# A change to a kernel

A Trainium2 kernel in raw Bass. Each change is traced through the code before it is run; then its result is given, and at the end why.

## The inputs

From the reference program:

~~~python
D_MODEL = 1024
BATCH = 1
SEQ = 2048
DEPTH = 1
GRID_W = 64
Q_BLOCK = 128
ROPE_THETA = 10000.0
EPS = 1e-6
D_MIX = D_MODEL
A_HEAD_DIM = 64
A_WIDTH = D_MIX // 2
A_HEADS = A_WIDTH // A_HEAD_DIM
A_KV_HEADS = 2
B_WIDTH = D_MIX - A_WIDTH
B_V_HEAD_DIM = 128
B_HEADS = B_WIDTH // B_V_HEAD_DIM
B_NOPE_DIM = 64
B_ROPE_DIM = 32
B_QK_DIM = B_NOPE_DIM + B_ROPE_DIM
B_Q_RANK = 384
B_KV_RANK = 256
_SIZES = (
    A_WIDTH,
    A_KV_HEADS * A_HEAD_DIM,
    A_KV_HEADS * A_HEAD_DIM,
    A_WIDTH,
    B_Q_RANK,
    B_KV_RANK,
    B_ROPE_DIM,
    B_WIDTH,
)
N_IN = int(sum(_SIZES))
_SPLITS = tuple(int(v) for v in np.cumsum(_SIZES)[:-1])
kernel_name = "hybrid_gqa_mla_parallel_groups"
_drawn_inputs = setup_inputs
def setup_inputs(seed: int = 0) -> dict:
    key = jax.random.key(seed)
    ks = jax.random.split(key, 16)
    f32 = jnp.float32
    def w(k, shape, fan_in):
        return jax.random.normal(k, shape, f32) * (fan_in ** -0.5)
    def gain(k, shape):
        return 1.0 + 0.02 * jax.random.normal(k, shape, f32)
    return {
        "x": jax.random.normal(ks[0], (BATCH, SEQ, D_MODEL), f32),
        "norm_in": gain(ks[1], (DEPTH, D_MODEL)),
        "w_in": w(ks[2], (DEPTH, D_MODEL, N_IN), D_MODEL),
        "a_q_norm": gain(ks[3], (DEPTH, A_HEAD_DIM)),
        "a_k_norm": gain(ks[4], (DEPTH, A_HEAD_DIM)),
        "b_cq_norm": gain(ks[5], (DEPTH, B_Q_RANK)),
        "b_ckv_norm": gain(ks[6], (DEPTH, B_KV_RANK)),
        "w_uq": w(ks[7], (DEPTH, B_Q_RANK, B_HEADS * B_QK_DIM), B_Q_RANK),
        "w_ukv": w(ks[8], (DEPTH, B_KV_RANK, B_HEADS * (B_NOPE_DIM + B_V_HEAD_DIM)), B_KV_RANK),
        "b_q_norm": gain(ks[9], (DEPTH, B_QK_DIM)),
        "b_k_norm": gain(ks[10], (DEPTH, B_QK_DIM)),
        "w_out": w(ks[11], (DEPTH, D_MIX, D_MODEL), D_MIX),
    }
def setup_inputs(seed=0):
    import zlib
    import numpy as np
    out = dict(_drawn_inputs(seed))
    spreads = {}
    factors = {'norm_in': 8.0,
     'a_q_norm': 8.0,
     'a_k_norm': 8.0,
     'b_cq_norm': 8.0,
     'b_ckv_norm': 8.0,
     'b_q_norm': 8.0,
     'b_k_norm': 8.0}
    for name, (base, spread) in spreads.items():
        noise = np.random.default_rng([zlib.crc32(name.encode()), seed]).standard_normal(out[name].shape)
        drawn = base * np.exp(spread * noise) if base else spread * noise
        out[name] = __import__('jax').numpy.asarray(drawn.astype(out[name].dtype))
    for name, factor in factors.items():
        out[name] = (out[name] * factor).astype(out[name].dtype)
    return out
~~~

## The kernel

This version passes the check below. Parts that the changes do not touch are left out, as marked.

~~~python
from contextlib import ExitStack
import numpy as np
import concourse.bass as bass
from concourse import mybir
F32 = mybir.dt.float32
F16 = mybir.dt.float16
ALU = mybir.AluOpType
ACT = mybir.ActivationFunctionType
AX = mybir.AxisListType.X
P = 128
SEQ, D = 2048, 1024
EPS = 1e-6
GRID_W, THETA = 64, 10000.0
HA, GA, DA = 8, 2, 64
# ... lines 15 to 19 left out
TILES = SEQ // P
PAIRS = TILES // 2
QB = 512
NQ = SEQ // QB
QT = QB // P
# ... lines 25 to 29 left out
ONE = 64.0
# ... lines 31 to 44 left out
class Early:
    def __init__(self, region):
# ... lines 47 to 49 left out
        self.ka_hl = [part(g * SEQ, SEQ) for g in range(GA)]
        self.ka_up = [part((GA + g) * SEQ, SEQ) for g in range(GA)]
        self.qa_hh = [part(2 * GA * SEQ + g * QB, QB) for g in range(GA)]
        self.qa_ml = [part(2 * GA * SEQ + (GA + g) * QB, QB) for g in range(GA)]
WS = 64.0
class Output:
    def __init__(self, nc, ctx, region, kept):
        sb = lambda n, s, d=F32: ctx.enter_context(nc.sbuf_tensor("out_" + n, s, d))
        sem = lambda n: ctx.enter_context(nc.semaphore("out_" + n))
        self.w_raw = sb("w_raw", [P, QB])
        self.w_new = sb("w_new", [P, 2, QB], F16)
        rows = lambda n: kept[:, n:n + 2 * D].bitcast(F32)
        split = lambda w: w.rearrange("p (s k c) -> p s k c", s=2, k=KT)
        self.w = [split(kept[:, 0:8 * D]), split(sb("w_right", [P, 8 * D], F16)[:, :])]
# ... lines 64 to 90 left out
def load_g(eng, o, t, h, G):
    eng.dma_start(o.gt[:, h, :], G[t]).then_inc(o.s_g[h], 16)
def load_y(eng, o, t, h, YA, YB):
    for g in range(GA):
        eng.dma_start(o.ya[:, h, g * 4:g * 4 + 4, :], YA[g].rearrange("h t p d -> t p h d")[t]).then_inc(o.s_y[h], 16)
    eng.dma_start(o.yb[:, h], YB.rearrange("h t p d -> t p h d")[t]).then_inc(o.s_y[h], 16)
# ... lines 97 to 99 left out
class Handover:
    def __init__(self, nc, ctx):
        sb = lambda n, s, d=F32: ctx.enter_context(nc.sbuf_tensor("hand_" + n, s, d))
        sem = lambda n: ctx.enter_context(nc.semaphore("hand_" + n))
        self.kept = sb("kept", [P, 2 * NCH * 2 * P + 2 * NZP + 2 * NZ], F16)
# ... lines 105 to 109 left out
        self.ident = sb("ident", [P, P], F16)
        self.part = sb("part", [P, 3, 2 * QSTEPS])
        self.rowmax = sb("rowmax", [P, QT])
        self.mpair = sb("mpair", [P, 3, 2, QT], F16)
        self.mx = ctx.enter_context(nc.psum_tensor("hand_mx", [P, 2, QB], F32))
# ... lines 115 to 128 left out
        self.s_mx = sem("max_pair")
        self.s_red = sem("max_pair_reduced")
        self.s_md = sem("max_chain")
        self.s_mr = [sem(f"max_rows{p}") for p in range(3)]
# ... lines 133 to 138 left out
def z_moves(zT, zhl, h, c0, c1, quadrants):
    halves, turned = zhl.rearrange("p (s c q t) -> p s c q t", s=2, c=NCH, q=4), zT.rearrange("p (s c) t -> p s c t", s=2)
    for g, d in moves(quadrants):
        end = min(c1, 5) if d == 3 else c1
        cols = slice(P * h + 32 * g, P * h + 32 * g + 32)
        yield turned[32 * d:32 * d + 32, :, c0:end, cols], halves[32 * g:32 * g + 32, :, c0:end, d, :]
def first_max_pair(pe, hand, early, n):
# ... lines 146 to 149 left out
    else:
        pe.wait_ge(hand.s_red, n)
    if n == EARLY_MAX:
        pe.wait_ge(hand.s_kst, PAIRS * KST)
    queries = slice(c // 2, QB, QT)
    for x in range(2):
        k0 = (c % 2 * 2 + x) * QB
        rows, k = (slice(0, 64), early.ka_hl[g]) if x == 0 else (slice(64, 128), early.ka_up[g])
        mm = pe.matmul(hand.mx[:, x, :], early.qa_hh[g][rows, queries], k[rows, k0:k0 + QB], start=True, stop=True)
    mm.then_inc(hand.s_mx, 1)
def first_reduce(dve, hand, n):
    g, c = FIRST_MAX[n]
    dve.wait_ge(hand.s_mx, n + 1)
    dve.tensor_reduce(hand.part[:, g, 2 * c:2 * c + 2], hand.mx[:, :, :], AX, ALU.max).then_inc(hand.s_red, 1)
def phase1(nc, early, hand, x, x_cols, w_in, w_uq, w_ukv, g_in, g_cq, g_ckv, g_heads, trig, eye, RS, QA, QBd, KBd, VA, VB, G):
    with ExitStack() as ctx:
        sb = lambda n, s, d=F32: ctx.enter_context(nc.sbuf_tensor("p1_" + n, s, d))
        ps = lambda n, s, d=F32: ctx.enter_context(nc.psum_tensor("p1_" + n, s, d))
        sem = lambda n: ctx.enter_context(nc.semaphore("p1_" + n))
        w_hi = sb("w_hi", [P, KT, NIN], F16)
        w_lo = sb("w_lo", [P, KT, NIN], F16)
        w_raw = early.raw
        uq_hi = sb("uq_hi", [P, 3, HB * DB], F16)
        uq_lo = sb("uq_lo", [P, 3, HB * DB], F16)
        ukv_hi = sb("ukv_hi", [P, 2, HB * (NOPE + DVB)], F16)
        ukv_lo = sb("ukv_lo", [P, 2, HB * (NOPE + DVB)], F16)
# ... lines 176 to 187 left out
        xT = sb("xT", [P, 2, 2, KT, P], F16)
        cq32 = sb("cq32", [P, 2, RQ])
        ckv32 = sb("ckv32", [P, 2, RKV + ROPE])
        lat_hi = sb("lat_hi", [P, RQ + RKV], F16)
        lat_lo = sb("lat_lo", [P, RQ + RKV], F16)
        latT = sb("latT", [P, 10, P], F16)
# ... lines 194 to 199 left out
        zk = junk[:, 640:768].bitcast(F16)
        ksq = junk[:, 768:896]
        va32 = sb("va32", [P, GA * DA])
        vb32 = sb("vb32", [P, HB, DVB])
        va = sb("va", [P, GA, 2 * DA + 1], F16)
        vb = sb("vb", [P, HB, 2 * DVB + 1], F16)
# ... lines 206 to 208 left out
        zk14 = junk[:, 896:1024].bitcast(F16)
        ident = hand.ident
        ring = [ps(f"ring{i}", [P, 512]) for i in range(3)]
        turned_hi = ps("turned_hi", [P, 8, P], F16)
        turned_lo = ps("turned_lo", [P, 8, P], F16)
# ... lines 214 to 216 left out
        s_const = sem("latent_gains_loaded")
# ... lines 218 to 312 left out
        def half(n, b):
            m = (depth[n] + 1) // 2
            return slice(0, m) if b == 0 else slice(m, depth[n])
        def loop(eng, first_pair, body):
            first_pair()
            with eng.Fori(1, PAIRS - 2) as i:
# ... lines 319 to 323 left out
        def keep_k(eng, pr, sem_k):
            for g in range(GA):
                rows = slice(64 * g, 64 * g + 64)
                for c, dsts in ((4, (early.ka_hl[g][0:64, :], early.ka_up[g][64:128, :])), (NCH + 4, (early.ka_hl[g][64:128, :],))):
                    for dst in dsts:
                        eng.dma_start(dst.rearrange("r (pr t) -> r pr t", pr=PAIRS)[:, pr, :], zT[rows, c, :]).then_inc(sem_k, 16)
        block = ctx.enter_context(nc.Block())
        @block.sync
        def _(sp):
# ... lines 333 to 339 left out
            def load_w(n):
                raw, src, gain, hi, lo = pieces[n]
# ... lines 342 to 345 left out
                for b in range(2):
                    sp.dma_start(raw[:, half(n, b), :], src[:, half(n, b), :]).then_inc(s_w[slots[n]][b], 16)
# ... lines 348 to 354 left out
            def first_pair():
# ... lines 356 to 363 left out
                sp.dma_start(gcq[:, :], g_cq.rearrange("l (k p) -> (l p) k", p=P), allow_slow_non_contiguous=True).then_inc(s_const, 16)
                sp.dma_start(gckv[:, :], g_ckv.rearrange("l (k p) -> (l p) k", p=P), allow_slow_non_contiguous=True).then_inc(s_const, 16)
# ... lines 366 to 414 left out
            def first_q():
                for g in range(GA):
                    for s, dsts in ((0, (early.qa_hh[g][0:64, :], early.qa_hh[g][64:128, :])), (1, (early.qa_ml[g][64:128, :],))):
                        src = QA[s].rearrange("(g h) (q two) r t -> g (h q) r two t", g=GA, two=2)[g, 0]
                        for dst in dsts:
                            sp.dma_start(dst.rearrange("r (two t) -> r two t", two=2), src).then_inc(s_q0, 16)
            def store_z(pr):
                keep_k(sp, pr, s_kst)
                for s in range(2):
                    for h2 in range(2):
                        rows = slice(64 * h2, 64 * h2 + 64)
                        sp.dma_start(QA[s].rearrange("(c h) pr r t -> h pr r c t", h=2)[h2, pr],
# ... lines 427 to 434 left out
            sp.wait_ge(s_fill, 2 * GA)
            sp.wait_ge(hand.s_md, 3)
            for r in range(2):
                sp.dma_start(early.qa_ml[0][r:r + 1, :], hand.mpair[:, 0, r, :]).then_inc(hand.s_mr[0], 16)
            store_g(T15)
        def spread_rstd(eng, t):
            eng.wait_ge(s_dx, t + 1)
            eng.dma_start(RS[t], stat[:, t % 2, 2:3]).then_inc(s_rs, 16)
            eng.wait_ge(s_rs, t * 16 - 16)
            if t > 3:
                eng.wait_ge(s_xs, t - 1)
            eng.dma_start(rsb[:, t % 2, :], RS[t].partition_broadcast(P)).then_inc(s_rsb[t % 2], 16)
        @block.gpsimd
        def _(pool):
# ... lines 449 to 455 left out
            for g in range(GA):
                pool.memset(early.ka_up[g][0:64, :], ONE).then_inc(s_fill, 1)
                pool.memset(early.qa_ml[g][0:64, :], 0.0).then_inc(s_fill, 1)
            for t in range(3, TILES):
                spread_rstd(pool, t)
        @block.scalar
        def _(act):
            def x_stat(t, h):
                st = stat[:, h, :]
                act.wait_ge(s_x, t * 16 + 16)
                act.activation(junk[:, 0:D], xin[:, :], ACT.Square, accum_out=st[:, 0:1]).then_inc(s_ax, 1)
# ... lines 467 to 469 left out
                act.activation(st[:, 1:2], st[:, 0:1], ACT.Sqrt, bias=eps[:, :], scale=1.0 / D).then_inc(s_ax, 1)
# ... lines 471 to 475 left out
            def evac(t, name, cols, *pairs, func=ACT.Copy):
                act.wait_ge(s_proj, turn(t, name) + 1)
                for dst, src in pairs:
                    last = act.activation(dst, src(ring[bank(t, name)][:, cols]), func)
# ... lines 480 to 489 left out
            def z_move(t, h, pr, c0=0, c1=NCH, quadrants=(2, 3)):
# ... lines 491 to 495 left out
                for dst, src in z_moves(zT, zhl, h, c0, c1, quadrants):
                    last = act.activation(dst, src, ACT.Copy)
# ... lines 498 to 502 left out
            def gate(t, name):
                if name == "ag" and not zero(t):
                    act.wait_ge(s_gst, t * 16)
                evac(t, name, slice(0, 512), (g32[:, 0:512] if name == "ag" else g32[:, 512:], whole),
                     func=ACT.Silu if early_x(t) else ACT.Copy)
            def split_hi(n, b):
                raw, src, gain, hi, lo = pieces[n]
# ... lines 510 to 515 left out
            def cq_out(t, h):
                if not early_x(t):
                    act.wait_ge(s_dlat, t * 2 - 2)
                evac(t, "cq", slice(0, RQ), (cq32[:, h, :], whole))
            def ckv_out(t, h):
                evac(t, "ckv", slice(0, RKV + ROPE), (ckv32[:, h, :], whole))
# ... lines 522 to 536 left out
            def aq_out(t, h):
                evac(t, "aq", slice(0, 512), (R[h][:, 0:512], whole))
            def akv_out(t, h):
                if not zero(t):
                    act.wait_ge(s_vlo, t)
                evac(t, "akv", slice(0, 256), (R[h][:, CAK:CBQ], lambda r: r[:, 0:128]), (va32[:, :], lambda r: r[:, 128:256]))
            def up_out(t, h):
                kb = R[h][:, CBK:NZ].rearrange("p (h d) -> p h d", d=DB)
                act.activation(kb[:, :, NOPE:DB], ckv32[:, h, RKV:RKV + ROPE].unsqueeze(1).to_broadcast([P, HB, ROPE]), ACT.Copy)
                evac(t, "uq", slice(0, 384), (R[h][:, CBQ:CBK], whole))
                for n in range(2):
                    heads = lambda r: r.rearrange("p (h d) -> p h d", d=NOPE + DVB)
                    evac(t, f"ukv{n}", slice(0, 384), (vb32[:, 2 * n:2 * n + 2, :], lambda r: heads(r)[:, :, NOPE:]),
# ... lines 550 to 588 left out
            def first_pair():
# ... lines 590 to 601 left out
                act.wait_ge(s_const, 32)
# ... lines 603 to 689 left out
        @block.vector
        def _(dve):
# ... lines 692 to 713 left out
            def z_move(t, h, pr, c0=0, c1=NCH, quadrants=(0, 1)):
# ... lines 715 to 718 left out
                for dst, src in z_moves(zT, zhl, h, c0, c1, quadrants):
                    last = dve.tensor_copy(dst, src)
# ... lines 721 to 732 left out
            def split_lo(n, b):
                raw, src, gain, hi, lo = pieces[n]
# ... lines 735 to 862 left out
            def last_k_chain():
                rk = R[1][:, CAK:CBQ].rearrange("p (h d) -> p h d", d=DA)
                parts, tr = ((rk, T2[:, CAK:CBQ].rearrange("p (h d) -> p h d", d=DA), GA, 0, 64),), trg[:, 1, :]
                dve.wait_ge(s_kdev, 1)
                refine(((8, 10, DA),), s_kc, 0)
                dve.tensor_tensor(rk, rk, rstat[:, 2, 8:10].unsqueeze(2).to_broadcast([P, GA, DA]), ALU.mult).then_inc(s_kc, 1)
# ... lines 869 to 880 left out
            def first_rows():
                dve.wait_ge(hand.s_red, len(FIRST_MAX))
                dve.tensor_reduce(hand.rowmax[:, :], hand.part[:, 0, :].rearrange("p (j k) -> p j k", k=4), AX, ALU.max).then_inc(hand.s_md, 1)
                dve.wait_ge(hand.s_md, 1)
                dve.tensor_scalar(hand.mpair[:, 0, 0, :], hand.rowmax[:, :], -1.0 / ONE, None, ALU.mult).then_inc(hand.s_md, 1)
                dve.wait_ge(hand.s_md, 2)
                dve.scalar_tensor_tensor(out=hand.mpair[:, 0, 1, :], in0=hand.rowmax[:, :], scalar=-1.0 / ONE,
                                         in1=hand.mpair[:, 0, 0, :], op0=ALU.mult, op1=ALU.subtract).then_inc(hand.s_md, 1)
            def first_pair():
# ... lines 890 to 900 left out
                dve.wait_ge(s_const, 32)
# ... lines 902 to 980 left out
        @block.tensor
        def _(pe):
# ... lines 983 to 985 left out
            def project(t, name, w, piece, steps, new, n_max={}):
# ... lines 987 to 989 left out
                for k, terms in enumerate(steps):
                    if new:
# ... lines 992 to 998 left out
            def proj_in(t, h, name, new, n_max={}):
                c0, w = PROJ[name]
                cols = slice(c0, c0 + w)
                steps = [[(xT[:, h, 0, k, :], w_hi[:, k, cols]), (xT[:, h, 0, k, :], w_lo[:, k, cols]),
                          (xT[:, h, 1, k, :], w_hi[:, k, cols])] for k in range(KT)]
                project(t, name, w, name, steps, new, n_max)
# ... lines 1005 to 1032 left out
            def up(t, new):
# ... lines 1034 to 1037 left out
                project(t, "uq", 384, "uq", steps, new)
                for n in range(2):
                    cols = slice(384 * n, 384 * n + 384)
                    steps = [[(latT[:, 3 + k, :], ukv_hi[:, k, cols]), (latT[:, 3 + k, :], ukv_lo[:, k, cols]),
                              (latT[:, 8 + k, :], ukv_hi[:, k, cols])] for k in range(2)]
                    project(t, f"ukv{n}", 384, "ukv", steps, new)
# ... lines 1044 to 1111 left out
class Freed:
    def __init__(self, ph, pl, vas, st, s_pv, s_exp, turns, steps):
# ... lines 1114 to 1116 left out
        self.po = [[st[:, b, c, :] for c in range(2)] for b in range(2)]
        self.s_pv, self.s_exp = s_pv, s_exp
        self.pv_grouped = (turns - 1) * steps + 2 * steps // 3
        self.exp_all = turns * steps
def output_stage(nc, ctx, o, free, x, YA, YB, G, out):
    sem = lambda n: ctx.enter_context(nc.semaphore("p3_" + n))
# ... lines 1123 to 1136 left out
    def loop(eng, body):
        for h in range(2):
            body(h, h, 0, True, False)
        with eng.Fori(1, PAIRS - 1) as i:
# ... lines 1141 to 1144 left out
    def sync(sp, store_last_y):
# ... lines 1146 to 1148 left out
        def tile(t, h, i, first, last):
            if first and h == 0:
                store_last_y()
            if last and h == 1:
                for c in range(2):
                    cols = slice(c * 512, (c + 1) * 512)
# ... lines 1155 to 1165 left out
    def scalar(act):
# ... lines 1167 to 1169 left out
        def y_moves(t, h, first):
# ... lines 1171 to 1173 left out
            for dst, src in o.moves(h, (2, 3)):
                end = act.activation(dst, src, ACT.Copy)
            end.then_inc(s_yta, 1)
        def tile(t, h, i, first, last):
# ... lines 1178 to 1181 left out
            if first and h == 1:
                y_moves(t, h, True)
                act.wait_ge(o.s_yst, SEQ // QB * HB * 48)
# ... lines 1185 to 1192 left out
    def vector(dve):
# ... lines 1194 to 1206 left out
        def y_moves(t, h, first):
# ... lines 1208 to 1210 left out
            for dst, src in o.moves(h, (0, 1)):
                end = dve.tensor_copy(dst, src)
            end.then_inc(s_ytd, 1)
        def residual(t, h, i, early):
            for c in range(2):
                cols = slice(c * 512, (c + 1) * 512)
# ... lines 1217 to 1240 left out
    def tensor(pe):
# ... lines 1242 to 1248 left out
                    pe.wait_ge(s_res, t * 2 - 3 + c)
                for k in range(KT):
                    pe.matmul(po[h][c][:, :], yT[:, h, 0, k, :], w[c][:, 0, k, :], start=k == 0, stop=False)
                    pe.matmul(po[h][c][:, :], yT[:, h, 0, k, :], w[c][:, 1, k, :], start=False, stop=False)
                for k in range(KT):
                    mm = pe.matmul(po[h][c][:, :], yT[:, h, 1, k, :], w[c][:, 0, k, :], start=False, stop=k == KT - 1)
                mm.then_inc(s_po, 1)
        pe.wait_ge(free.s_exp, free.exp_all)
        loop(pe, tile)
    return sync, scalar, vector, tensor
def phase2(nc, early, hand, o, x, QA, QBd, KBd, VA, VB, YA, YB, G, w_out, out):
    STEPS = 8
    HALF = 3 * STEPS
    N = SEQ // QB * HB
    N32, NP = 4, 12
    MPAIRS = 8
    LEAD = 11
# ... lines 1266 to 1271 stand in the diff
    KW = 2 * QB
    with ExitStack() as ctx:
        sb = lambda n, s, d=F32: ctx.enter_context(nc.sbuf_tensor("p2_" + n, s, d))
        ps = lambda n, s, d=F32: ctx.enter_context(nc.psum_tensor("p2_" + n, s, d))
        sem = lambda n: ctx.enter_context(nc.semaphore("p2_" + n))
        ka_hl, ka_up = early.ka_hl, early.ka_up
        qa_hh, qa_ml = early.qa_hh, early.qa_ml
        vas_all = sb("vas", [P, TILES * GA * (2 * DA + 1)], F16)
        vas = vas_all[:, :].rearrange("p (t g c) -> p t g c", t=TILES, g=GA)
        kb_1 = sb("kb_1", [P, SEQ], F16)
        kb_2 = sb("kb_2", [P, SEQ], F16)
        kb_3 = sb("kb_3", [98, SEQ], F16)
# ... lines 1284 to 1289 stand in the diff
        p32 = sb("p32", [P, N32, KW])
        ph = sb("ph", [P, NP, 2, QB], F16)
        pl = sb("pl", [P, NP, 2, QB], F16)
        part, rowmax, mpair, mx = hand.part, hand.rowmax, hand.mpair, hand.mx
        acc_sb = sb("acc_sb", [P, QT, 2 * DA + 1])
        rden = sb("rden", [P, QT])
        ysum = sb("ysum", [P, QT, DVB])
        yout = sb("yout", [P, 2, QT, DVB])
        st = ps("st", [P, 2, 2, QB])
        acc = ps("acc", [P, 2, 512])
# ... lines 1300 to 1305 stand in the diff
        s_const = sem("constants")
        s_mx, s_red, s_md, s_mr = hand.s_mx, hand.s_red, hand.s_md, hand.s_mr
        s_st = sem("scores")
        s_exp = sem("exp_done")
        s_hi = sem("p_hi_act")
        s_hid = sem("p_hi_dve")
        s_lo = sem("p_lo_dve")
        s_lop = sem("p_lo_pool")
        s_pv = sem("pv_done")
        s_acc = sem("acc_copied")
        s_rden = sem("rden")
        s_y = sem("y_chain")
        s_yst = o.s_yst
        UNITS = [(0, "a"), (1, "a"), (0, "b")]
        def y_before(i, pos):
            return i * 5 + 2 * pos
        def lo_done(eng, i, s, b):
            eng.wait_ge(s_lo if b == 0 else s_lop, i * HALF + s + 1)
        def dve_steps(i):
            return DVE_HI_LAST if isinstance(i, int) and i == N - 1 else DVE_HI
        def hi_done(eng, i, s):
            if s < 0:
                i, s = i - 1, s + HALF
            turn_hi = dve_steps(i)
            dve_before = len([c for c in turn_hi if c < s])
            if s in turn_hi:
                eng.wait_ge(s_hid, i * len(DVE_HI) + dve_before + 1)
# ... lines 1333 to 1339 stand in the diff
                    act_on(i - 1, 2, False)
            else:
                act_on(i, pos, first and pos == 0)
        def loop(eng, body):
            body(0, True, False)
            with eng.Fori(1, N - 1) as i:
                body(i, False, False)
            body(N - 1, False, True)
        turned = [acc[:, b, :].bitcast(F16).rearrange("p (c t) -> p c t", c=8) for b in range(2)]
        free = Freed(ph, pl, vas_all, st, s_pv, s_exp, N, HALF)
        out_sync, out_scalar, out_vector, out_tensor = output_stage(nc, ctx, o, free, x, YA, YB, G, out)
        block = ctx.enter_context(nc.Block())
        @block.sync
        def _(sp):
            def load_q(i, pos):
                g, kind = UNITS[pos]
                if kind == "a":
                    for s, dsts in ((0, (qa_hh[g][0:64, :], qa_hh[g][64:128, :])), (1, (qa_ml[g][64:128, :],))):
                        src = QA[s].rearrange("(g h) (q two) r t -> g (h q) r two t", g=GA, two=2)[g, i]
                        for dst in dsts:
                            sp.dma_start(dst.rearrange("r (two t) -> r two t", two=2), src).then_inc(s_q[pos], 16)
                else:
                    for dst, s, r0, r1 in ((qb_1[0:96, :], 0, 0, 96), (qb_1[96:128, :], 0, 0, 32),
                                           (qb_2[0:64, :], 0, 32, 96), (qb_2[64:128, :], 1, 0, 64),
# ... lines 1364 to 1369 stand in the diff
                                       (kb_3[0:32, :], 0, 64, 96), (kb_3[64:96, :], 0, 64, 96)):
                    src = KBd[s, h].rearrange("pr r t -> r pr t")[r0:r1]
                    sp.dma_start(dst.rearrange("r (pr t) -> r pr t", pr=PAIRS), src).then_inc(s_kb, 16)
            def load_bm(i, h):
                sp.dma_start(kb_m[:, :].rearrange("r (pr t) -> r pr t", pr=PAIRS),
                             KBd[0, h].rearrange("pr r t -> r pr t")).then_inc(s_bm, 16)
                sp.dma_start(qb_m[:, :].rearrange("r (two t) -> r two t", two=2),
                             QBd[0].rearrange("h (q two) r t -> (h q) r two t", two=2)[i]).then_inc(s_bm, 16)
            def load_vb(h):
                sp.dma_start(vbs[:, :, :], VB.rearrange("t p h c -> h p t c")[h]).then_inc(s_vb, 16)
            def store_y(i, pos):
                sp.wait_ge(s_y, y_before(i, pos) + (2 if pos < 2 else 1))
                g, kind = UNITS[pos]
                if kind == "a":
                    sp.dma_start(YA[g].rearrange("h (q j) p d -> (h q) p j d", j=QT)[i], yout[:, pos % 2, :, 0:DA]).then_inc(s_yst, 16)
                else:
                    sp.dma_start(YB.rearrange("h (q j) p d -> (h q) p j d", j=QT)[i], yout[:, pos % 2, :, :]).then_inc(s_yst, 16)
            def max_rows(i, pos):
                g, kind = UNITS[pos]
                u = i * 3 + pos
                sp.wait_ge(s_md, u * 3 + 3)
                if i > 0:
                    sp.wait_ge(s_st, (i - 1) * HALF + (pos + 1) * STEPS)
# ... lines 1393 to 1398 stand in the diff
                                 hand.zT[0:DB, c0 + c:c0 + c + 4, :]).then_inc(hand.s_zst, 16)
            def store_last_q(half, c0):
                for h2 in range(2):
                    rows = slice(64 * h2, 64 * h2 + 64)
                    sp.dma_start(QA[half].rearrange("(c h) pr r t -> h pr r c t", h=2)[h2, PAIRS - 1],
                                 hand.zT[rows, c0:c0 + 4, :]).then_inc(hand.s_zst, 16)
            sp.wait_ge(hand.s_vst, TILES * 32)
            sp.dma_start(vas[:, :, :, :], VA.rearrange("t p g c -> p t g c")).then_inc(s_va, 16)
            sp.wait_ge(hand.s_outa, 1)
            store_last(0, 0)
            sp.wait_ge(hand.s_zst, (PAIRS - 1) * ZST + 32)
            load_bm(0, 0)
            sp.wait_ge(hand.s_outd, 1)
            store_last(1, NCH)
            w_rows = w_out.rearrange("l (k p) n -> (l p) k n", p=P)
            def load_piece(n):
                cols = slice(n // KT * 512, n // KT * 512 + 512)
                sp.dma_start(o.w_raw[:, :], w_rows[:, n % KT, cols]).then_inc(o.s_wout, 16)
# ... lines 1417 to 1428 stand in the diff
                    load_kb(0)
                    load_vb(0)
                    load_piece(0)
                if not more:
                    sp.wait_ge(s_yst, i * 48 - 48)
                    sp.wait_ge(hand.s_gst, TILES * 16)
                    for t in range(2):
                        load_g(sp, o, t, t, G)
                        load_y(sp, o, t, t, YA, YB)
                if i > 0:
                    sp.wait_ge(s_pv, i * HALF)
                    load_vb(i // NQ)
                    store_y(i - 1, 2)
                max_rows(i, 2)
                store_y(i, 0)
                if more:
                    sp.wait_ge(s_mx, i * HALF + HALF)
# ... lines 1446 to 1451 stand in the diff
                    store_last_q(1, NCH)
                if i == 0:
                    sp.wait_ge(hand.s_zst, PAIRS * ZST)
                store_y(i, 1)
                if more:
                    max_rows(i + 1, 0)
                    sp.wait_ge(s_st, i * HALF + HALF)
                    load_q(i + 1, 2)
                    load_kb((i + 1) // NQ)
                place_piece(i)
                if more:
                    load_piece(i + 1)
            sp.wait_ge(o.s_yg, 2)
            load_g(sp, o, 2, 0, G)
            load_y(sp, o, 2, 0, YA, YB)
            out_sync(sp, lambda: store_y(N - 1, 2))
        @block.gpsimd
        def _(pool):
            def unit(i, pos, first):
                u = i * 3 + pos
                kind = UNITS[pos][1]
                w = DA if kind == "a" else DVB
                pool.wait_ge(s_acc, u + 1)
                if kind == "a":
                    pool.tensor_tensor(ysum[:, :, 0:w], acc_sb[:, :, 0:DA], acc_sb[:, :, DA:2 * DA], ALU.add).then_inc(s_y, 1)
                    src = ysum[:, :, 0:w]
                    pool.wait_ge(s_y, y_before(i, pos) + 1)
                else:
                    src = acc_sb[:, :, 0:w]
                pool.wait_ge(s_rden, u + 1)
                if not first:
                    pool.wait_ge(s_yst, u * 16)
                pool.tensor_tensor(yout[:, pos % 2, :, 0:w], src, rden[:, :].unsqueeze(2).to_broadcast([P, QT, w]),
                                   ALU.mult).then_inc(s_y, 1)
            def lo(i, s, first):
                n = i * HALF + s
                hi_done(pool, i, s)
                if not (first and s < NP):
                    pool.wait_ge(s_pv, n + 1 - NP)
                pool.tensor_tensor(pl[:, s % NP, 1, :], p32[:, s % N32, QB:], ph[:, s % NP, 1, :], ALU.subtract).then_inc(s_lop, 1)
            def body(i, first, last):
                for s in range(HALF):
# ... lines 1494 to 1502 stand in the diff
        def _(act):
            def copy_acc(i, pos, first):
                act.wait_ge(s_pv, i * HALF + pos * STEPS + STEPS)
                if not first:
                    act.wait_ge(s_y, y_before(i, pos))
                act.activation(acc_sb[:, :, :].rearrange("p (b j) c -> p b j c", b=2), accv, ACT.Copy).then_inc(s_acc, 1)
            def step(i, s, first):
                n = i * HALF + s
                scale = float(1.0 / np.sqrt(DA if UNITS[s // STEPS][1] == "a" else DB))
                act.wait_ge(s_st, n + 1)
                if not (first and s < N32):
                    lo_done(act, i, s - N32, 0)
                    lo_done(act, i, s - N32, 1)
                act.activation(p32[:, s % N32, :], st[:, s % 2, :, :].rearrange("p a b -> p (a b)"), ACT.Exp,
                               scale=scale).then_inc(s_exp, 1)
                if s in COPY_AT:
                    unit_of(i, COPY_AT[s], copy_acc, first)
                if s in dve_steps(i):
                    return
                act.wait_ge(s_exp, n + 1)
# ... lines 1523 to 1525 left out
            def body(i, first, last):
                for s in range(HALF):
                    step(i, s, first)
# ... lines 1529 to 1557 left out
            def y_moves():
                act.wait_ge(o.s_yl, 1)
                for dst, src in o.moves(0, (3,)):
                    end = act.activation(dst, src, ACT.Copy)
                end.then_inc(o.s_yta, 1)
# ... lines 1563 to 1567 left out
        @block.vector
        def _(dve):
            def reduce(i, e):
                c = e % MPAIRS
                dve.wait_ge(s_mx, i * HALF + e + 1)
                dve.tensor_reduce(part[:, e // MPAIRS % 3, 2 * c:2 * c + 2], mx[:, :, :], AX, ALU.max).then_inc(s_red, 1)
            def max_done(i, upos, start):
                pos, u = upos % 3, i * 3 + upos
                dve.wait_ge(s_red, (u + 1) * MPAIRS)
                dve.tensor_reduce(rowmax[:, :], part[:, pos, :].rearrange("p (j k) -> p j k", k=4), AX, ALU.max).then_inc(s_md, 1)
                if not start:
                    rows_done(dve, i + upos // 3 - 1, pos)
                dve.wait_ge(s_md, u * 3 + 1)
                dve.tensor_scalar(mpair[:, pos, 0, :], rowmax[:, :], -1.0 / ONE, None, ALU.mult).then_inc(s_md, 1)
                dve.wait_ge(s_md, u * 3 + 2)
                dve.scalar_tensor_tensor(out=mpair[:, pos, 1, :], in0=rowmax[:, :], scalar=-1.0 / ONE,
                                         in1=mpair[:, pos, 0, :], op0=ALU.mult, op1=ALU.subtract).then_inc(s_md, 1)
            def hi(i, s, first):
                n = i * HALF + s
                dve.wait_ge(s_exp, n + 1)
# ... lines 1588 to 1590 left out
            def lo(i, s, first):
                n = i * HALF + s
# ... lines 1593 to 1595 left out
                dve.tensor_tensor(pl[:, s % NP, 0, :], p32[:, s % N32, 0:QB], ph[:, s % NP, 0, :], ALU.subtract).then_inc(s_lo, 1)
# ... lines 1597 to 1601 left out
            def body(i, first, last):
                for s in range(HALF):
                    if not (last and s + LEAD >= HALF):
                        reduce(i, s + LEAD)
                        if (s + LEAD) % MPAIRS == MPAIRS - 1:
                            max_done(i, (s + LEAD) // MPAIRS, first and s + LEAD < HALF)
# ... lines 1608 to 1630 left out
            def y_moves():
                dve.wait_ge(o.s_yl, 1)
                for dst, src in o.moves(0, (0, 1, 2)):
                    end = dve.tensor_copy(dst, src)
                end.then_inc(o.s_ytd, 1)
# ... lines 1636 to 1644 left out
            dve.wait_ge(s_mx, LEAD)
            dve.tensor_reduce(part[:, 1, 2:4], mx[:, :, :], AX, ALU.max).then_inc(s_red, 1)
# ... lines 1647 to 1651 left out
            lo(N - 1, HALF - 1, False)
# ... lines 1653 to 1656 left out
            out_vector(dve)
        @block.tensor
        def _(pe):
            def max_pair(i, e, start):
                pos, c = e // MPAIRS, e % MPAIRS
                g, kind = UNITS[pos % 3]
                if not start:
                    pe.wait_ge(s_red, i * HALF + e)
                if c == 0:
                    loaded(i + pos // 3, pos % 3)
                queries = slice(c // 2, QB, QT)
                for x in range(2):
                    k0 = (c % 2 * 2 + x) * QB
                    keys = slice(k0, k0 + QB)
                    if kind == "a":
                        rows, k = (slice(0, 64), ka_hl[g]) if x == 0 else (slice(64, 128), ka_up[g])
                        mm = pe.matmul(mx[:, x, :], qa_hh[g][rows, queries], k[rows, keys], start=True, stop=True)
# ... lines 1674 to 1679 stand in the diff
                        pe.wait_ge(s_q[pos], i * 48)
                else:
                    pe.wait_ge(s_bm, i * 32 + 32)
            def scores(i, s, first):
                pos = s // STEPS
                g, kind = UNITS[pos]
                n = i * HALF + s
# ... lines 1687 to 1693 stand in the diff
                    pe.wait_ge(s_exp, n - 1)
                for b in range(2):
                    k0 = (s % STEPS * 2 + b) * P
                    keys = slice(k0, k0 + P)
                    out = st[:, s % 2, b, :]
                    if kind == "a":
                        pe.matmul(out, ka_hl[g][:, keys], qa_hh[g][:, :], start=True, stop=False)
                        end = pe.matmul(out, ka_up[g][:, keys], qa_ml[g][:, :], start=False, stop=True)
                    else:
                        pe.matmul(out, kb_1[:, keys], qb_1[:, :], start=True, stop=False)
                        pe.matmul(out, kb_2[:, keys], qb_2[:, :], start=False, stop=False)
                if kind == "b":
                    for b, r0 in ((0, 0), (1, 64)):
                        k0 = (s % STEPS * 2 + b) * P
                        end = pe.matmul(st[:, s % 2, b, :], kb_3[r0:r0 + 34, k0:k0 + P], qb_3[r0:r0 + 34, :],
                                        start=False, stop=True)
                end.then_inc(s_st, 1)
            def pv(i, v, first):
                s, b, pos = v // 2, v % 2, v // (2 * STEPS)
                g, kind = UNITS[pos % 3]
                slot = s % NP
                k = s % STEPS
# ... lines 1716 to 1722 left out
                    if k == 0 and pos == 2:
                        pe.wait_ge(s_vb, i * 16 + 16)
                    hi_done(pe, i, s)
                lo_done(pe, i, s, b)
                t = 2 * k + b
                for j in range(QT):
                    hi, lo = ph[:, slot, b, j * P:(j + 1) * P], pl[:, slot, b, j * P:(j + 1) * P]
                    a = accv[:, j // 2, j % 2, :]
                    new, end = t == 0 and j % 2 == 0, t == TILES - 1
                    if kind == "a":
                        pe.matmul(a, hi, vas[:, t, g, :], start=new, stop=False, skip_group_check=True)
                        last = pe.matmul(a[:, DA:], lo, vas[:, t, g, DA:], start=False, stop=end, skip_group_check=True)
                    else:
                        pe.matmul(a, hi, vbs[:, t, DVB:], start=new, stop=False, skip_group_check=True)
                        pe.matmul(a[:, 0:DVB], hi, vbs[:, t, 0:DVB], start=False, stop=False, skip_group_check=True)
                        last = pe.matmul(a, lo, vbs[:, t, DVB:], start=False, stop=end, skip_group_check=True)
                if b == 1:
                    last.then_inc(s_pv, 1)
# ... lines 1741 to 1749 stand in the diff
                        if not (first and v < 0):
                            pv(i, v, first)
                        v += 1
            def turn_heads(to, n, rows, z):
                for c in range(len(z)):
                    end = pe.transpose(turned[to][0:rows, n + c, :], z[c], hand.ident[:, :])
                return end
            def latent_heads(z):
                return [z[:, CBQ + c * P:CBQ + c * P + DB] for c in range(2 * HB)]
            def grouped_heads(z):
                return [z[:, c * P:c * P + P] for c in range(HA // 2)]
            def turn_hi():
                pe.wait_ge(hand.s_zh, TILES)
                turn_heads(0, 0, DB, latent_heads(hand.zh)).then_inc(hand.s_turn, 1)
            def turn_lo():
                pe.wait_ge(hand.s_zl, TILES)
                turn_heads(1, 0, DB, latent_heads(hand.zl)).then_inc(hand.s_turn, 1)
# ... lines 1767 to 1772 left out
            pe.wait_ge(s_red, len(FIRST_MAX))
            max_pair(0, MPAIRS + 1, True)
            loop(pe, body)
            for v in range(2 * HALF - PV_CARRY, 2 * HALF):
                pv(N - 1, v, False)
            out_tensor(pe)
def layer(nc, x, x_cols, w_in, w_uq, w_ukv, g_in, g_cq, g_ckv, g_heads, trig, eye, w_out, out):
    dram = lambda n, s, d=F16: nc.dram_tensor("scratch_" + n, s, d, kind="Internal").ap()
    QA = dram("qa", [2, HA, PAIRS, DA, 2 * P])
    QBd = dram("qb", [2, HB, PAIRS, DB, 2 * P])
    KBd = dram("kb", [2, HB, PAIRS, DB, 2 * P])
    VA = dram("va", [TILES, P, GA, 2 * DA + 1])
# ... lines 1785 to 1787 left out
    YA = dram("ya", [GA, HB, TILES, P, DA], F32)
    YB = dram("yb", [HB, TILES, P, DVB], F32)
    with ExitStack() as ctx:
        region = ctx.enter_context(nc.sbuf_tensor("early", [P, 2 * KT * 512 * 2], F16))
        early = Early(region[:, :])
        hand = Handover(nc, ctx)
        phase1(nc, early, hand, x, x_cols, w_in, w_uq, w_ukv, g_in, g_cq, g_ckv, g_heads, trig, eye, RS, QA, QBd, KBd, VA, VB, G)
        o = Output(nc, ctx, region[:, :], hand.kept)
        phase2(nc, early, hand, o, x, QA, QBd, KBd, VA, VB, YA, YB, G, w_out, out)
def kernel(**inputs):
# ... lines 1798 to 1800 left out
    heads = [a["a_q_norm"]] * HA + [a["a_k_norm"]] * GA + [a["b_q_norm"]] * HB + [a["b_k_norm"]] * HB
# ... lines 1802 to 1808 left out
    for name, v in named.items():
        arrays[f"in_{name}"] = v
        args.append(nc.dram_tensor(f"in_{name}", v.shape, mybir.dt.from_np(v.dtype), kind="ExternalInput").ap())
    args.append(nc.dram_tensor("out_0", (1, SEQ, D), F32, kind="ExternalOutput").ap())
# ... lines 1813 to 1815 left out
~~~

## The check

Each version is built for the chip and then run in the instruction-level simulator with its race detector on. The run must end, and the outputs must be finite and agree with the reference within bounds. A version can fail by a data race, a semaphore race, a deadlock, NaN or inf, wrong values, a read of memory that it has not written, or a refusal by the build. The simulator fills memory that was never written with NaN and refuses most reads of bytes that still belong to an earlier tile. The race detector takes semaphore waits and drains, with what follows from them, as order. Queue order serves between TensorE's matmuls and transposes, except in the row-tile case below; on another engine it does not order a compute instruction's write after an earlier compute instruction's read, whatever the distance. It also counts as data races, when nothing orders them, two engines on one PSUM bank and 32-partition quadrant, reads included; two matmuls from different row tiles of one tiling mode into one bank and quadrant; and two Pool instructions in which different Q7 cores both read or both write the same 16 partitions, the cores being counted from each operand's start partition. A wait on an engine's compute instruction covers its earlier compute instructions. Most reads of SBUF or PSUM bytes last written under another tensor's name are refused, padding included.

## Change 1, to the kernel above

~~~diff
--- before.py
+++ after.py
@@ -1266,6 +1266,7 @@
     PV_HALVES = [1, 2, 1, 2, 2, 1, 3, 2] + [3, 2, 3, 3, 2, 2, 3, 3] + [2, 2, 2, 2, 1, 1, 2, 1]
     PV_CARRY = 9
     COPY_AT = {5: -1, 11: 0, 18: 1}
+    PAIRED = (0, 1, 2, 3, 14, 15)
     DVE_HI = (5, 11, 18)
     DVE_HI_LAST = (5, 11, 14, 18, 21)
     W_HI_AT, W_HI_FIRST, W_LO_AT, W_LO_LAST = 11, 19, 22, 13
@@ -1284,6 +1285,9 @@
         kb_m = sb("kb_m", [DB, SEQ], F16)
         qb_m = sb("qb_m", [DB, QB], F16)
         vbs = sb("vbs", [P, TILES, 2 * DVB + 1], F16)
+        qa_low = sb("qa_low", [64, GA, QB], F16)
+        shift = sb("shift", [P, GA, QB], F16)
+        ones = sb("ones", [P, P], F16)
         qb_1 = sb("qb_1", [P, QB], F16)
         qb_2 = sb("qb_2", [P, QB], F16)
         qb_3 = sb("qb_3", [98, QB], F16)
@@ -1300,6 +1304,7 @@
         accv = acc[:, :, 0:258].rearrange("p b (j c) -> p b j c", j=2)
         s_va = sem("va_loaded")
         s_q = [sem(f"q_loaded{p}") for p in range(3)]
+        s_ql = [sem(f"q_low_loaded{g}") for g in range(GA)]
         s_kb = sem("kb_loaded")
         s_bm = sem("b_max_loaded")
         s_vb = sem("vb_loaded")
@@ -1333,7 +1338,10 @@
             else:
                 eng.wait_ge(s_hi, i * (HALF - len(DVE_HI)) + s - dve_before + 1)
         def rows_done(eng, i, pos):
-            eng.wait_ge(s_mr[pos], (i + 1) * (32 if UNITS[pos][1] == "a" else 64))
+            if pos == 0:
+                eng.wait_ge(s_mr[0], i * 160 + 32)
+            else:
+                eng.wait_ge(s_mr[pos], (i + 1) * (160 if UNITS[pos][1] == "a" else 64))
         def unit_of(i, pos, act_on, first):
             if pos < 0:
                 if not first:
@@ -1364,6 +1372,9 @@
                                            (qb_3[0:32, :], 1, 64, 96), (qb_3[64:96, :], 1, 64, 96)):
                         src = QBd[s].rearrange("h (q two) r t -> (h q) r two t", two=2)[i]
                         sp.dma_start(dst.rearrange("r (two t) -> r two t", two=2), src[r0:r1]).then_inc(s_q[pos], 16)
+            def load_q_low(i, g):
+                src = QA[1].rearrange("(g h) (q two) r t -> g (h q) r two t", g=GA, two=2)[g, i]
+                sp.dma_start(qa_low[:, g, :].rearrange("r (two t) -> r two t", two=2), src).then_inc(s_ql[g], 16)
             def load_kb(h):
                 for dst, s, r0, r1 in ((kb_1[0:96, :], 0, 0, 96), (kb_1[96:128, :], 1, 0, 32),
                                        (kb_2[0:64, :], 1, 32, 96), (kb_2[64:128, :], 0, 0, 64),
@@ -1393,6 +1404,10 @@
                 for dst, r0 in ((qa_ml[g], 0),) if kind == "a" else ((qb_3, 32), (qb_3, 96)):
                     for r in range(2):
                         sp.dma_start(dst[r0 + r:r0 + r + 1, :], mpair[:, pos, r, :]).then_inc(s_mr[pos], 16)
+                if kind == "a":
+                    for r0 in (0, 32, 64, 96):
+                        for r in range(2):
+                            sp.dma_start(shift[r0 + r:r0 + r + 1, g, :], mpair[:, pos, r, :]).then_inc(s_mr[pos], 16)
             def store_last(half, c0):
                 for dst, c in ((KBd, 9), (QBd, 5)):
                     sp.dma_start(dst[half].rearrange("h pr r t -> pr r h t")[PAIRS - 1],
@@ -1417,12 +1432,14 @@
             def place_piece(n):
                 sp.wait_ge(o.s_wlo, n + 1)
                 sp.dma_start(o.w[n // KT][:, :, n % KT, :], o.w_new[:, :, :]).then_inc(o.s_win, 16)
+            load_q_low(0, 1)
             for i in range(N):
                 more = i + 1 < N
                 max_rows(i, 1)
                 if more:
                     sp.wait_ge(s_st, i * HALF + STEPS)
                     load_q(i + 1, 0)
+                    load_q_low(i + 1, 0)
                 if i == 0:
                     sp.wait_ge(hand.s_zst, (PAIRS - 1) * ZST + 64)
                     load_q(0, 2)
@@ -1446,6 +1463,7 @@
                     load_bm(i + 1, (i + 1) // NQ)
                     sp.wait_ge(s_st, i * HALF + 2 * STEPS)
                     load_q(i + 1, 1)
+                    load_q_low(i + 1, 1)
                 if i == 0:
                     sp.wait_ge(hand.s_outa, 2)
                     store_last_q(0, 0)
@@ -1494,9 +1512,11 @@
                     lo(i, s, first)
                     if s in COPY_AT:
                         unit_of(i, COPY_AT[s], unit, first)
+            pool.memset(ones[:, :], ONE).then_inc(s_const, 1)
+            pool.wait_ge(s_const, 1)
             pool.memset(kb_3[32:34, :], ONE).then_inc(s_const, 1)
             pool.memset(kb_3[96:98, :], ONE).then_inc(s_const, 1)
-            pool.wait_ge(s_const, 2)
+            pool.wait_ge(s_const, 3)
             loop(pool, body)
             unit(N - 1, 2, False)
         @block.scalar
@@ -1674,6 +1694,65 @@
                     else:
                         mm = pe.matmul(mx[:, x, :], qb_m[:, queries], kb_m[:, keys], start=True, stop=True)
                 mm.then_inc(s_mx, 1)
+            def grouped_pair(i, s):
+                pos = s // STEPS
+                g = UNITS[pos][0]
+                n = i * HALF + s
+                first_step = s % 2 == 0
+                if s % STEPS == 0:
+                    rows_done(pe, i, pos)
+                if first_step and s % STEPS in (0, 6):
+                    pe.wait_ge(s_const, 3)
+                    if pos == 0:
+                        pe.wait_ge(s_ql[0], i * 16)
+                    else:
+                        pe.wait_ge(s_ql[1], i * 16 + 16)
+                u = (s + LEAD) // MPAIRS
+                gm, c = UNITS[u % 3][0], (s + LEAD) % MPAIRS
+                queries = slice(c // 2, QB, QT)
+                block = lambda step, b: slice((step % STEPS * 2 + b) * P, (step % STEPS * 2 + b + 1) * P)
+                def direct(b, new):
+                    return pe.matmul(st[:, s % 2, b, :], ka_hl[g][:, block(s, b)], qa_hh[g][:, :], start=new, stop=False)
+                def low_top(step, b, new):
+                    return pe.matmul(st[:, step % 2, b, :], ka_hl[g][0:64, block(step, b)], qa_low[:, g, :], start=new, stop=False)
+                def low_bottom(b):
+                    return pe.matmul(st[:, s % 2, b, :], ka_up[g][64:128, block(s, b)], qa_ml[g][64:128, :], start=False, stop=False)
+                def max_top(x):
+                    k0 = (c % 2 * 2 + x) * QB
+                    return pe.matmul(mx[:, x, :], qa_hh[gm][0:64, queries], ka_hl[gm][0:64, k0:k0 + QB], start=True, stop=True)
+                def max_bottom(x):
+                    k0 = (c % 2 * 2 + x) * QB
+                    return pe.matmul(mx[:, x, :], qa_hh[gm][64:128, queries], ka_up[gm][64:128, k0:k0 + QB], start=True, stop=True)
+                def shifted(b, r0):
+                    return pe.matmul(st[:, s % 2, b, :], ones[r0:r0 + 2, :], shift[r0:r0 + 2, g, :], start=False, stop=True)
+                if first_step:
+                    pe.wait_ge(s_exp, n - 1)
+                    for b in range(2):
+                        direct(b, True)
+                    pe.wait_ge(s_red, n + LEAD)
+                    if c == 0:
+                        loaded(i + u // 3, u % 3)
+                    low_top(s, 0, False)
+                    low_bottom(1)
+                    max_top(0)
+                    for b in range(2):
+                        end = shifted(b, 64 + 32 * b)
+                    end.then_inc(s_st, 1)
+                    pe.wait_ge(s_exp, n)
+                    max_bottom(1).then_inc(s_mx, 1)
+                    low_top(s + 1, 0, True)
+                else:
+                    direct(0, False)
+                    direct(1, True)
+                    pe.wait_ge(s_red, n + LEAD)
+                    if c == 0:
+                        loaded(i + u // 3, u % 3)
+                    max_top(0)
+                    low_bottom(1)
+                    max_bottom(1).then_inc(s_mx, 1)
+                    for b in range(2):
+                        end = shifted(b, 32 * b)
+                    end.then_inc(s_st, 1)
             def loaded(i, pos):
                 if UNITS[pos][1] == "a":
                     if not zero(i):
@@ -1687,7 +1766,7 @@
                 if s % STEPS == 0:
                     rows_done(pe, i, pos)
                     if kind == "b":
-                        pe.wait_ge(s_const, 2)
+                        pe.wait_ge(s_const, 3)
                         pe.wait_ge(s_kb, i * 96 + 96)
                         pe.wait_ge(s_q[pos], i * 96 + 96)
                 if not (first and s < 2):
@@ -1741,9 +1820,12 @@
             def body(i, first, last):
                 v = -PV_CARRY
                 for s in range(HALF):
-                    scores(i, s, first)
-                    if not (last and s + LEAD >= HALF):
-                        max_pair(i, s + LEAD, False)
+                    if s in PAIRED and not first and not (last and s + LEAD >= HALF):
+                        grouped_pair(i, s)
+                    else:
+                        scores(i, s, first)
+                        if not (last and s + LEAD >= HALF):
+                            max_pair(i, s + LEAD, False)
                     if first and s < 3:
                         (turn_hi, turn_lo, turn_grouped)[s]()
                     for _ in range(PV_HALVES[s]):
~~~

### Trace

1. The hunks in order.
- `PAIRED = (0, 1, 2, 3, 14, 15)` is a new constant.
- New SBUF: `qa_low` (2048 B per partition), `shift` (2048 B), `ones` (256 B).
- New semaphores `s_ql[0]`, `s_ql[1]`.
- `rows_done` takes new counts on `s_mr`.
- `load_q_low` is a new DMA from `QA[1]`.
- `max_rows` gains eight one-row DMAs into `shift` for kind "a".
- SP calls `load_q_low(0, 1)` before its loop, `load_q_low(i + 1, 0)` and `load_q_low(i + 1, 1)` inside it.
- Pool fills `ones`; `s_const` now ends at 3.
- `grouped_pair` replaces `scores` plus `max_pair` on the paired steps, touching the `st` and `mx` banks.
- The PE wait on `s_const` becomes 3, and `body` selects between the two paths.

2. Which steps are paired? The condition is not first, and in the last body also `s + LEAD < 24`. At i=1..14, steps 0-3, 14 and 15 are paired. At i=15, steps 14 and 15 give 25 and 26, so both fall back to `scores`, while 0-3 stay paired. An even step never loses its odd partner. With `s + LEAD` = 11..14 and 25, 26, c is 3..6, 1, 2, so `loaded` is not called here; steps 5, 13 and 21 call it through `max_pair`.

3. Do the `s_mr` counts fit? Phase 1 issues two DMAs for unit 0, giving 32. Each `max_rows(i+1, 0)` adds 2+8 DMAs, or 160: i=1 waits 192 and i=15 waits 2432, matching `i * 160 + 32`. For pos 1, i=0 adds 160 and waits 160; i=1 waits 320. The DVE overwrite of `mpair` uses the same `rows_done`, so it also follows the `shift` DMAs. Pos 2 keeps 64. The counts close.

4. Is `shift` overwritten under a reader? `max_rows(i, pos)` waits `s_st >= (i-1)*24 + (pos+1)*8`. For pos 1 that is after step 15, whose increment sits on the last `shifted`; for pos 0 it is after step 7. Rows 0,1,32,33,64,65,96,97 are written and exactly those are read. `shift[:, 0]` is unwritten at i=0, but the first body never takes `grouped_pair`. That closes.

5. Is `ones` ready? Pool memsets all 128 partitions; PE waits `s_const >= 3`. All three Pool instructions are counted, so the wait needs the full total.

6. PSUM banks. In an even step, bank `st[0,0]` gets the full direct product, `low_top` on rows 0-63, then the shift product at row 64; `st[0,1]` gets direct, `low_bottom` on rows 64-127, then the shift product at row 96. The 64-row and two-row tiles are of different tiling modes, so neither is a pair of row tiles of one mode. In an odd step `st[1,0]` gets `low_top`, direct, then row 0; `st[1,1]` gets direct, `low_bottom`, then row 32. For kind "a", `mx[0]` always comes from the top half and `mx[1]` from the bottom. No two different row tiles of one mode share a bank.

7. Could ACT still be reading `st[1,0]` when `low_top(s + 1, 0, True)` starts? Its predecessor is exp n-1, whose completion makes `s_exp` n; PE waits exactly n. DVE reading `mx` is covered by `s_red >= n + LEAD`, as in `max_pair`.

8. Could the earlier exp wait deadlock? At step 14, PE needs exp 13, which follows the copy at 11, which needs `s_pv = i*24 + 8`. PV halves through step 13 total 14+15 = 29, less the carry 9, or 20, so all 16 halves of unit 0 were issued. At step 0 the previous copy at 18 needs 32 halves and 39 are issued. The DVE lines that would show each `lo` beside its reduce are left out; nothing printed makes a cycle.

9. Values. Each block gets `ka_hl` times `qa_hh`, K high times Q low once, and 64 times the two shift rows. Start flags: the even direct is new; odd bank 0 starts on `low_top` and odd bank 1 on direct. Each product is present once, with one start.

10. `qa_low[:, 0]`: `load_q_low(1, 0)` raises `s_ql[0]` to 16 and PE at i=1 waits 16. `load_q_low(2, 0)` is issued after `s_st >= 32`, which comes after that wait and after the reads of steps 0-3. It closes, as does the source: SP waited `hand.s_zst >= (PAIRS-1)*ZST + 32` before reading the first query block.

11. `qa_low[:, 1]`: `load_q_low(0, 1)` writes all 64 rows and adds 16 to `s_ql[1]`. Who waits for it before `load_q_low(1, 1)` writes those same bytes? During i=0 the first body runs `scores` only, and `scores` has no `s_ql` wait. SP issues the second load after `s_st >= 16`. PE reached that point through `s_mr[1]`, `s_q` and other semaphores, none incremented by the first `qa_low` load. The first wait on `s_ql[1]` is at i=1, s=14, for 32, after both loads were issued.

12. Does the shared SP queue order the two? The Trainium skill (DMA: Bandwidth & Descriptors) says that DMAs through one engine and queue are not ordered in their writes, and that completion is not FIFO per issuing engine; only the full increment means that all data landed. The later `max_rows(0, 1)` DMAs reaching their count are not taken here as proof that the earlier load is complete. This is a write-write overlap on `qa_low[0:64, 1, :]`. Real timing leaves a long gap, but no printed wait supplies the order.

13. Later `qa_low[:, 1]` loads: `load_q_low(2, 1)` is issued after `s_st >= 40`, reached after the wait for 32, so it is ordered. The fault is confined to the first two loads.

14. The remaining places close in count, values and banks. The unwaited first load, overwritten by the second, is on every schedule's path, so a data race is the forecast. The doubt is whether the detector credits the later same-queue DMA completions as covering the first load.

Verdict before the run: it fails with a data race (chance of passing: 36 in 100).

### Result

The version passed the check. It also gave the right result on a Trainium2 chip.

## Why change 1 passed

A near version failed with a data race:

~~~text
RaceCondition: Serialization hazard (Pool instruction with Q7 core 2 writing SBUF partitions 32-47 then Pool instruction with Q7 core 0 writing SBUF partitions 32-47): the earlier instruction is Pool instruction #41 and engine Pool is only synchronized with Pool instructions through #40 when the current instruction issues; two Q7 cores both reading, or both writing, the same 16 SBUF partitions at the same time can corrupt data and hang the Pool engine (seen on trn2 hardware). Make the Pool engine wait for the earlier instruction's completion before it issues the current one.
Earlier instruction:
[cut]
~~~

From that version to this one:

~~~diff
--- before.py
+++ after.py
@@ -1514,4 +1514,5 @@
                         unit_of(i, COPY_AT[s], unit, first)
             pool.memset(ones[:, :], ONE).then_inc(s_const, 1)
+            pool.wait_ge(s_const, 1)
             pool.memset(kb_3[32:34, :], ONE).then_inc(s_const, 1)
             pool.memset(kb_3[96:98, :], ONE).then_inc(s_const, 1)
~~~

The weak point is the Pool start-up. `pool.memset(ones[:, :], ONE)` starts at partition 0, so core 2 writes 32-47 and core 6 writes 96-111. `kb_3[32:34, :]` and `kb_3[96:98, :]` start at 32 and 96, so core 0 writes in each of those groups. The deciding rule, from the message and the stated check, is that two cores writing the same 16 partitions need a completion wait, although the tensors differ.

`pool.wait_ge(s_const, 1)` supplies it. Only the `ones` memset has incremented `s_const` by then. The two `kb_3` memsets both use core 0, and the wait for 3 precedes the loop. The near version lacks only the first wait; its message names core 2 then core 0 on 32-47, likely `ones` and `kb_3[32:34, :]`.

The forecast race on `qa_low` was not reported. `load_q_low(0, 1)` precedes `max_rows(0, 1)` on SP; PE waits for those rows through `rows_done` before its step 8 scores, and SP waits `s_st` 16 before the second load. This likely orders the writes. The chip's correct run shows no guarantee there.

The trace in hindsight. Step 12 went wrong as a forecast: "no printed wait supplies the order". It did not take the later `max_rows(0, 1)` counts as proof of the first load, which they likely are. The printed chain `load_q_low(0, 1)`, `max_rows(0, 1)`, `rows_done`, `s_st` 16, `load_q_low(1, 1)` was there to follow. Step 11 listed those waits but stopped at their not being `s_ql`. As a caution step 12 agrees with the skill page. Step 14 named this very doubt, then still forecast the race.

Step 5 asked only whether `ones` was ready for PE. It never counted Q7 cores from each memset's start partition and never mentioned `pool.wait_ge(s_const, 1)`, the real protection. The operands starting at 0, 32 and 96 showed the risk. The other counts recheck: 192 and 2432 on `s_mr`, 20 and 39 halves.

To carry over. When a full-height Pool memset is added before narrow ones on other start partitions, count each operand's cores from its own start and look for a completion wait between them, even if the tensors are unrelated.
